# A change to a kernel

A Trainium2 kernel in raw Bass. Each change is traced through the code before it is run; then its result is given, and at the end why.

## The inputs

From the reference program:

~~~python
D_MODEL = 1024
BATCH = 1
SEQ = 256
DEPTH = 1
DEC_BATCH = 1
DEC_SEQ = 64
PAST_LEN = 512
CHUNK = 64
Q_BLOCK = 128
FOX_HD = 64
FOX_HEADS = (D_MODEL // 2) // FOX_HD
FOX_W = FOX_HEADS * FOX_HD
DIFF_HD = 64
DIFF_HEADS = (D_MODEL // 2) // (2 * DIFF_HD)
DIFF_W = DIFF_HEADS * 2 * DIFF_HD
MIX_WIDTH = FOX_W + DIFF_W
OFF_FQ = 0
OFF_FK = OFF_FQ + FOX_W
OFF_FV = OFF_FK + FOX_W
OFF_FF = OFF_FV + FOX_W
OFF_DQ = OFF_FF + FOX_HEADS
OFF_DK = OFF_DQ + DIFF_W
OFF_DV = OFF_DK + DIFF_W
IN_COLS = OFF_DV + DIFF_W
NUM_BUCKETS = 32
MAX_DISTANCE = 128
N_EXPERTS = 32
TOP_K = 4
D_FF = D_MODEL
SWIGLU_LIMIT = 7.0
SWIGLU_ALPHA = 1.702
PLE_DIM = 256
NORM_EPS = 1e-6
SUBLN_EPS = 1e-5
NEG_INF = -1e30
FORGET_BIAS_INIT = 2.0
kernel_name = "fox_diff_hybrid_moe_stream_step"
_drawn_inputs = setup_inputs
def setup_inputs(seed: int = 0) -> dict:
    key = jax.random.key(seed)
    ks = iter(jax.random.split(key, 40))
    f32 = jnp.float32
    def nrm(shape, scale=1.0):
        return jax.random.normal(next(ks), shape, f32) * scale
    inp = {}
    inp["x_prompt"] = nrm((BATCH, SEQ, D_MODEL))
    inp["x_sample"] = nrm((DEC_BATCH, DEC_SEQ, D_MODEL))
    inp["p_prompt"] = nrm((DEPTH, BATCH, SEQ, PLE_DIM))
    inp["p_sample"] = nrm((DEPTH, DEC_BATCH, DEC_SEQ, PLE_DIM))
    inp["cache_fox_k"] = nrm((DEPTH, DEC_BATCH, PAST_LEN, FOX_HEADS, FOX_HD))
    inp["cache_fox_v"] = nrm((DEPTH, DEC_BATCH, PAST_LEN, FOX_HEADS, FOX_HD))
    inp["cache_fox_logf"] = jax.nn.log_sigmoid(FORGET_BIAS_INIT + nrm((DEPTH, DEC_BATCH, PAST_LEN, FOX_HEADS)))
    inp["cache_diff_k"] = nrm((DEPTH, DEC_BATCH, PAST_LEN, DIFF_HEADS, 2, DIFF_HD))
    inp["cache_diff_v"] = nrm((DEPTH, DEC_BATCH, PAST_LEN, DIFF_HEADS, 2 * DIFF_HD))
    inp["g_mix"] = 1.0 + nrm((DEPTH, D_MODEL), 0.02)
    inp["w_in"] = nrm((DEPTH, D_MODEL, IN_COLS), D_MODEL ** -0.5)
    inp["b_forget"] = FORGET_BIAS_INIT + nrm((DEPTH, FOX_HEADS), 0.1)
    inp["diff_lambda"] = nrm((DEPTH, 4, DIFF_HD), 0.1)
    inp["diff_subln_g"] = 1.0 + nrm((DEPTH, 2 * DIFF_HD), 0.02)
    inp["rel_bias_table"] = nrm((NUM_BUCKETS, DIFF_HEADS), 0.1)
    inp["w_o"] = nrm((DEPTH, MIX_WIDTH, D_MODEL), MIX_WIDTH ** -0.5)
    inp["g_ffn"] = 1.0 + nrm((DEPTH, D_MODEL), 0.02)
    inp["w_router"] = nrm((DEPTH, D_MODEL, N_EXPERTS), D_MODEL ** -0.5)
    inp["b_router"] = nrm((DEPTH, N_EXPERTS), 0.01)
    inp["w_gate"] = nrm((DEPTH, N_EXPERTS, D_MODEL, D_FF), D_MODEL ** -0.5)
    inp["b_gate"] = nrm((DEPTH, N_EXPERTS, D_FF), 0.01)
    inp["w_up"] = nrm((DEPTH, N_EXPERTS, D_MODEL, D_FF), D_MODEL ** -0.5)
    inp["b_up"] = nrm((DEPTH, N_EXPERTS, D_FF), 0.01)
    inp["w_down"] = nrm((DEPTH, N_EXPERTS, D_FF, D_MODEL), D_FF ** -0.5)
    inp["b_down"] = nrm((DEPTH, N_EXPERTS, D_MODEL), 0.01)
    inp["g_ple"] = 1.0 + nrm((DEPTH, D_MODEL), 0.02)
    inp["w_ple_gate"] = nrm((DEPTH, D_MODEL, D_MODEL), D_MODEL ** -0.5)
    inp["w_ple_proj"] = nrm((DEPTH, PLE_DIM, D_MODEL), PLE_DIM ** -0.5)
    inp["g_final"] = 1.0 + nrm((D_MODEL,), 0.02)
    return inp
def setup_inputs(seed=0):
    import zlib
    import numpy as np
    out = dict(_drawn_inputs(seed))
    spreads = {}
    factors = {'b_gate': 8.0, 'b_up': 8.0, 'b_down': 8.0, 'g_ple': 44.966, 'g_final': 7.454}
    for name, (base, spread) in spreads.items():
        noise = np.random.default_rng([zlib.crc32(name.encode()), seed]).standard_normal(out[name].shape)
        drawn = base * np.exp(spread * noise) if base else spread * noise
        out[name] = jnp.asarray(drawn.astype(out[name].dtype))
    for name, factor in factors.items():
        out[name] = (out[name] * factor).astype(out[name].dtype)
    return out
~~~

## The kernel

This version passes the check below. Parts that the changes do not touch are left out, as marked.

~~~python
from contextlib import ExitStack
import itertools
import math
import numpy as np
import concourse.bass as bass
from concourse import mybir
F32 = mybir.dt.float32
BF16 = mybir.dt.bfloat16
I32 = mybir.dt.int32
U32 = mybir.dt.uint32
ALU = mybir.AluOpType
ACT = mybir.ActivationFunctionType
AXX = mybir.AxisListType.X
P = 128
D = 1024
DC = D // P
SEQ, DEC, PAST = 256, 64, 512
NTOK = SEQ + DEC
ROWS = [128, 128, 64]
COL = [64, 192, 0]
NT = 3
FH, HD = 8, 64
DH = 4
GW = 512
CHUNK = 64
OFF_FF = 3 * GW
NEG = -1e30
SCALE = 1.0 / math.sqrt(HD)
LAMBDA_INIT = 0.8 - 0.6 * math.exp(-0.3 * 0)
EPS, SUB_EPS = 1e-6, 1e-5
NE, TOPK = 32, 4
LIMIT, ALPHA = 7.0, 1.702
NB, MAXD = 32, 128
KEYS = PAST + NTOK
SLOTS = 64
RUNS = NTOK // SLOTS
EXTRA = NTOK * TOPK // (SLOTS + 1) + 1
STATIC = 4
DOUBLES = (6, 18)
ND = len(DOUBLES)
BASE = NE + ND
RIDERS = tuple(d + k + 1 for k, d in enumerate(DOUBLES))
ITEMS = BASE + EXTRA
COLS = ITEMS + 2
FAR = 4096
RING = 8
PPI = 6
GROUP = 4
LAST = (4, 5, 6, 7, 0, 1)
QC = 4
CHUNK_SLOTS = 8
SC = [(0, 128), (128, 384), (384, 960)]
SW = 960
BC = [(512, 640), (384, 640), (0, 576)]
BW = 640
def t5_ranges():
    nb, me = NB // 2, NB // 4
    rels = list(range(-(PAST + P - 1), P))
    out = []
    for rel in rels:
        n = abs(rel)
        nf = np.float32(max(n, me))
        large = me + int(np.float32(np.log(nf / np.float32(me)) / np.float32(math.log(MAXD / me))) * np.float32(nb - me))
        b = (nb if rel > 0 else 0) + (n if n < me else min(large, nb - 1))
        if out and out[-1][0] == b:
            out[-1][2] = rel
        else:
            out.append([b, rel, rel])
    return out, rels[0]
def build(nc, A, O):
    ctx = ExitStack()
    with ctx:
        def sb(name, shape, dt=F32):
            return ctx.enter_context(nc.sbuf_tensor(name, shape, dt))
        def sem(name):
            return ctx.enter_context(nc.semaphore(name))
        ps = ctx.enter_context(nc.psum_tensor("ps", [P, 8, 512], F32))
        psf = ps[:, :, :].rearrange("p b n -> p (b n)")
        ring = sb("ring", [P, RING, DC * 512])
        X = sb("X", [P, NT, D])
        H = sb("H", [P, NT, D])
        hT = sb("hT", [P, DC, NTOK])
        area = sb("area", [P, 9216])
        def piece4(slot):
            return ring[:, slot, :].rearrange("p (c n) -> p c n", c=QC)
        def piece(slot):
            return ring[:, slot, :].rearrange("p (c n) -> p c n", c=DC)
        qT = [area[:, x * 1280:(x + 1) * 1280].rearrange("p (m n) -> p m n", m=4) for x in range(2)]
        kT = [area[:, 2560 + x * 3328:2560 + (x + 1) * 3328].rearrange("p (m n) -> p m n", m=4) for x in range(2)]
        kcache = [ring[:, 5, x * 2048:(x + 1) * 2048].rearrange("p (t n) -> p t n", t=4) for x in range(2)]
        vnew = [ring[:, 5, x * 1536:(x + 1) * 1536].rearrange("p (t n) -> p t n", t=3) for x in range(2)]
        vcache = [ring[:, 6, x * 2048:(x + 1) * 2048].rearrange("p (t n) -> p t n", t=4) for x in range(2)]
        relb = ring[:, 7, 0:4 * BW].rearrange("p (h n) -> p h n", h=4)
        o = 4 * BW
        upto = ring[:, 7, o:o + 576]
        o += 576
        causal = ring[:, 7, o:o + BW]
        o += BW
        dlam = ring[:, 7, o:o + 256]
        S = ring[:, 1, 0:4 * SW].rearrange("p (b n) -> p b n", b=4)
        PTs = ring[:, 2, 0:1408].rearrange("p (b n) -> p b n", b=2)
        logs = ring[:, 2, 1408:1408 + 2 * KEYS].rearrange("p (b n) -> p b n", b=2)
        krow = [ring[:, 0, x * 1536:(x + 1) * 1536].rearrange("p (t n) -> p t n", t=3) for x in range(2)]
        CT = ring[0:FH, 5, 3072:3072 + KEYS]
        a = 0
        def cut(n):
            nonlocal a
            a += n
            return area[:, a - n:a]
        tokT = cut(GW).rearrange("p (c n s) -> p c n s", c=QC, n=2)
        actT = cut(GW).rearrange("p (c n s) -> p c n s", c=QC, n=2)
        tok_rows, gate, sig, up, act, yrow = [cut(GW) for _ in range(6)]
        past_rows = a
        bias32 = area[0:3 * NE, 0:3 * D]
        bparts = cut(3 * D // 2)[0:3 * NE, :].bitcast(BF16).rearrange("p (r n) -> p r n", r=3)
        sel = cut(SLOTS // 2)[0:3 * NE, :].bitcast(BF16)
        ident_e = cut(NE)[0:3 * NE, :]
        pick = cut(NT * SLOTS).rearrange("p (t n) -> p t n", t=NT)
        iota_s = cut(SLOTS)
        posm = cut(NT * NE).rearrange("p (t n) -> p t n", t=NT)
        slotv = cut(NT * NE).rearrange("p (t n) -> p t n", t=NT)
        place = cut(NT * NE).rearrange("p (t n) -> p t n", t=NT)
        slotc = cut(NT)
        iota_e = cut(NE)
        L = cut(NT * NE).rearrange("p (t n) -> p t n", t=NT)
        masks = cut(TOPK * NT * NE).rearrange("p (k t n) -> p k t n", k=TOPK, t=NT)
        mask = masks[:, TOPK - 1]
        first = cut(COLS)
        mask4 = cut(NT * P).rearrange("p (t n) -> p t n", t=NT)
        pair_of = cut(P)
        thr = cut(1)
        eid = cut(1)
        need = cut(1)
        rank = cut(1)
        pairs = cut(EXTRA)
        iota_x = cut(EXTRA)
        tabf = cut(COLS)
        tokT_2 = cut(GW).rearrange("p (c n s) -> p c n s", c=QC, n=2)
        score, order, swap = cut(NE), cut(NE), cut(NE)
        here, there = cut(NE), cut(NE)
        two = cut(8)
        moved = cut(4)
        row_of = cut(1)
        covered = cut(1)
        loadf = cut(COLS)
        wcol = cut(NT)
        wpart = cut(NT * TOPK).rearrange("p (t n) -> p t n", t=NT)
        prow = area[:, 9216 - NT * 256:9216].rearrange("p (t n) -> p t n", t=NT)
        assert a <= 9216 - NT * 256 and all(d % GROUP == GROUP - 2 for d in DOUBLES)
        ident = sb("ident", [P, P])
        below = sb("below", [P, P])
        ones = sb("ones", [P, P])
        grow = sb("grow", [24, P])
        gT = sb("gT", [P, 24])
        wff = sb("wff", [P, DC, FH])
        wr = sb("wr", [P, DC, NE])
        br = sb("br", [P, NE])
        bf = sb("bf", [P, FH])
        subg = sb("subg", [P, P])
        z = sb("z", [P, 4, NT * FH])
        LF = sb("LF", [P, NT, FH])
        LC = sb("LC", [P, 4, FH])
        cq = sb("cq", [P, NT, FH])
        tabT = sb("tabT", [DH, NB])
        ss = sb("ss", [P, 4, NT])
        half = sb("half", [P, 12])
        ssd = sb("ssd", [P, NT, DH])
        mx = sb("mx", [P, 16, NT])
        rs = sb("rs", [P, 16, NT])
        ri = sb("ri", [P, 16, NT])
        cc = sb("cc", [P, DH, NT])
        lam = sb("lam", [P, 4])
        top = sb("top", [P, NT, 8])
        topi = sb("topi", [P, NT, 8], U32)
        topf = sb("topf", [P, NT, 8])
        w4 = sb("w4", [P, NT, TOPK])
        wsum = sb("wsum", [P, 4, NT])
        tok4 = sb("tok4", [P, NT])
        rowtab = sb("rowtab", [P, COLS], U32)
        rowi = sb("rowi", [P, 1], U32)
        far = sb("far", [P, 1])
        gE = sb("gE", [P, 2, QC])
        itemtab = sb("itemtab", [1, COLS], I32)
        loadtab = sb("loadtab", [1, COLS], I32)
# ... lines 185 to 205 left out
        yscr = nc.dram_tensor("expert_rows", [NTOK * TOPK * 2, GW], F32, kind="Internal").ap()
        cscr = nc.dram_tensor("running_logs", [FH, KEYS], F32, kind="Internal").ap()
        rvec = nc.dram_tensor("rel_vector", [DH, 768], F32, kind="Internal").ap()
        rscr = nc.dram_tensor("rel_by_distance", [DH, P, 769], F32, kind="Internal").ap()
# ... lines 210 to 235 left out
        pick_ok, sel_ok, rows_ps, num_ps, rows_sb, rownum_ok = [sem(n) for n in ("pick_ok", "sel_ok", "rows_ps", "num_ps", "rows_sb", "rownum_ok")]
# ... lines 237 to 249 left out
        OFF_D = OFF_FF + FH
        OFF = {(1, "q"): OFF_D, (1, "k"): OFF_D + GW, (1, "v"): OFF_D + 2 * GW, (0, "q"): 0, (0, "k"): GW, (0, "v"): 2 * GW}
        PRODUCTS = [(1, "q", 0), (1, "k", 0),
# ... lines 253 to 259 left out
        BEFORE, EARLY = 2, 7
        FILL = [5, 2, 3, 3, 3, 2, 2, 0, 0]
        FILLED = [BEFORE + sum(FILL[:p]) for p in range(len(FILL) + 1)]
        assert FILLED[-1] == len(PRODUCTS)
        CHUNKS = [i for i, (x, kind, m) in enumerate(PRODUCTS) if kind != "v"]
        def product_bank(i):
            return (4, 7, 4, 7, 5, 6, 4)[i] if i < EARLY else 7
        def bank_before(i):
            return max([k for k in range(i) if product_bank(k) == product_bank(i)], default=None)
        def chunk(k):
            o = (k % CHUNK_SLOTS) * DC * P
            return chunks[:, o:o + DC * P].rearrange("p (c n) -> p c n", c=DC)
        def out_bank(i):
            return 6 + (i % 2 if i >= 8 else 0)
        def score_bank(u):
            return 2 * (u % 2)
        OUT_PRE = 10 * 16
# ... lines 277 to 279 left out
        UNITS = [(1, u // 2, u % 2) for u in range(8)] + [(0, h // 2, h % 2) for h in range(8)]
        OUTS = [(2 * i, 2 * i + 1) for i in range(DH)] + [(8 + h,) for h in range(FH)]
        OUT_OF = {u: i for i, us in enumerate(OUTS) for u in us}
        NU, NO = len(UNITS), len(OUTS)
        PAIRS = NU // 2
        LAST_FILL = 6
        def outs_of(p):
            return [i for i, us in enumerate(OUTS) if 0 <= p < PAIRS and us[0] // 2 == p]
        def lin(i, m, a=0):
            reg, c, step = i
            return c * m + a if reg is None else reg * (step * m) + (c * m + a)
        def item(i, d=0):
            return (i[0], i[1] + d, i[2])
        def at(c):
            return (None, c, 1)
        def slot_of(q):
            return q % RING
        TAIL = (0, 2, 1)
        def gate_bank(t):
            return (0, 2, 6)[t]
        SIDE = ((2, None, 5), (0, 0, 0), (0, 1, 1), (1, 0, 2), (1, 1, 5))
        def side_result(t, h):
            return ple_pair if h is None else hflat[:, t * D + h * GW:t * D + (h + 1) * GW]
        def side(t, h):
            if t < 2:
                return side_result(t, h)
            return ple_pair[0:DEC, :] if h == 0 else ple_low
        SIDE_BANKS = (5, 4)
        FIRST = at(0)
        G_BANK, U_BANK, Y_BANK, ROWS_BANK, TOK_BANK, ACT_BANK, TAB_BANK, NUM_BANK = range(8)
        POS_BANKS, COUNT_BANK = (5, 5, 3), 4
        def down(tile, n):
            return tile[n * SLOTS:(n + 1) * SLOTS, :]
        @block.sync
        def _(sp):
# ... lines 315 to 320 left out
            def load_chunk(k):
                x, kind, m = PRODUCTS[CHUNKS[k]]
                o = OFF[x, kind] + m * P
                sp.dma_start(chunk(k), w_in[:, :, o:o + P]).then_inc(wqk[k % CHUNK_SLOTS], 16)
            def load_values(x):
                sp.dma_start(wv, w_in[:, :, OFF[x, "v"]:OFF[x, "v"] + GW]).then_inc(wv_in, 16)
# ... lines 327 to 333 left out
            def load(e, s, slot):
                src = wexp[s // 2][bass.ds(e, 1), s % 2].rearrange("a p c n -> (a p) c n") if not isinstance(e, int) else wexp[s // 2][e, s % 2]
                sp.dma_start(piece4(slot), src).then_inc(wst[slot], 16)
            def load_logs(h):
                if h >= 2:
                    sp.wait_ge(s_sb, 2 * DH + h - 1)
                sp.dma_start(logs[:, h % 2, :], cscr[h:h + 1, :].to_broadcast([P, KEYS])).then_inc(logs_in[h % 2], 16)
# ... lines 341 to 372 left out
            for q in (3, 4):
                load(0, q, q)
            for q in range(RING, GROUP * PPI):
                sp.wait_ge(piece_used, q - RING + 1)
                load(q // PPI, q % PPI, slot_of(q))
            sp.wait_ge(items_ok, 1)
            def loaded(i):
                return sp.value_load(loadtab[0:1, bass.ds(lin(i, 1), 1)], min_val=0, max_val=NE - 1)
            def load_all(ld):
                e = loaded(ld)
                for s in range(PPI):
                    sp.wait_ge(piece_used, lin(ld, PPI, s + 1 - RING))
                    load(e, s, slot_of(ld[1] * PPI + s))
            with sp.Fori(1, NE // GROUP - 1) as j:
                for d in range(GROUP):
                    load_all((j, d, GROUP))
            for c in range(NE - GROUP, NE - 2):
                load_all(at(c))
            nl = sp.value_load(cnti[0:1, 0:1], min_val=NE - 1, max_val=NE + EXTRA - 1)
            with sp.Fori(NE - 2, nl + 1) as j:
                e = loaded((j, 0, 1))
                for s in range(PPI):
                    sp.wait_ge(piece_used, lin((j, 0, 1), PPI, s + 1 - PPI))
                    load(e, s, LAST[s])
            def rows_back(t):
                r = ROWS[t]
                src = yscr[2 * t * P * TOPK:2 * (t * P + r) * TOPK, :].rearrange("(p k h) n -> p k (h n)", k=TOPK, h=2)
                sp.wait_ge(piece_used, nl * PPI + (t + 1))
                for k in range(TOPK):
                    sp.dma_start(Yg[t][0:r, k, :], src[:, k, :]).then_inc(yg[t][k], 16)
# ... lines 403 to 416 left out
        def _(pool):
            g = nc.gpsimd
            n = 0
            def link(ins):
                nonlocal n
                n += 1
                ins.then_inc(pool_seq, 1)
                pool.wait_ge(pool_seq, n)
            def tri(tile, base, width, op, fill):
                return g.affine_select(out=tile, in_=tile, compare_op=op, fill=fill, base=base,
                                       pattern=[[1, width]], channel_multiplier=-1)
# ... lines 428 to 438 left out
            def power(tile, width, scale, eps, src_sem, src_n, dst_sem):
                pool.wait_ge(src_sem, src_n)
                link(g.tensor_scalar(tile, tile, scale, eps, ALU.mult, ALU.add))
                g.tensor_tensor(tile, tile, half[0:tile.shape[0], 0:width], ALU.pow).then_inc(dst_sem, 1)
            def norm_power(k, t):
                n = t if k < 2 else TAIL.index(t)
                power(ss[0:ROWS[t], k, t:t + 1], 1, 1.0 / D, EPS, sumsq, NT * k + n + 1, rstd_ok)
# ... lines 446 to 498 left out
            pool.sem_inc(yrow_free, 1)
            with pool.Fori(0, n1) as i:
                pool.wait_ge(rowi_ok, i + 1)
                pool.wait_ge(y_sb, i + 1)
# ... lines 503 to 512 left out
        def _(act_e):
            s = nc.scalar
            n = 0
            def link(ins):
                nonlocal n
                n += 1
                ins.then_inc(act_seq, 1)
                act_e.wait_ge(act_seq, n)
            for i, nm in enumerate(("g_mix", "g_ffn", "g_ple")):
                s.dma_start(grow[8 * i:8 * i + 8, :], A[nm][0].rearrange("(c p) -> c p", p=P)).then_inc(g_in, 16)
            with nc.allow_non_contiguous_dma(reason="128 table entries, transposed"):
                s.dma_start(tabT[:, :], A["rel_bias_table"].rearrange("b h -> h b")).then_inc(tab_in, 16)
            def squares(k, t):
                r = ROWS[t]
                out = H[0:r, t, :] if k < 2 else Yg[t][0:r, k - 2, :]
                s.activation(out, X[0:r, t, :], ACT.Square, accum_out=ss[0:r, k, t:t + 1]).then_inc(sumsq, 1)
            def evac_T(k, gi):
                for j, c in enumerate((4, 5, 6, 7, 0, 1, 2, 3)):
                    act_e.wait_ge(hT_ps, DC * k + j + 1)
                    s.activation(hT[:, c, :], ps[:, c, 0:NTOK], ACT.Copy, scale=gT[:, 8 * gi + c:8 * gi + c + 1]).then_inc(hT_sb, 1)
# ... lines 533 to 565 left out
            def evac_PT(i):
                act_e.wait_ge(pt_ps, i + 1)
                if i >= 2:
                    act_e.wait_ge(o_ps, i - 1)
                s.activation(PTs[:, i % 2, 0:384], ps[:, 4, 0:384], ACT.Copy)
                s.activation(PTs[:, i % 2, 384:640], ps[:, 5, 0:256], ACT.Copy)
                s.activation(PTs[0:64, i % 2, 640:704], ps[0:64, 5, 256:320], ACT.Copy).then_inc(pt_sb, 1)
            def evac_O(i):
                act_e.wait_ge(o_ps, i + 1)
                w, c0 = (P, GW + i * P) if i < DH else (HD, (i - DH) * HD)
                for t in range(NT):
                    r = ROWS[t]
                    u = OUTS[i][0]
                    last = s.activation(H[0:r, t, c0:c0 + w], ps[0:r, out_bank(i), t * P:t * P + w], ACT.Copy,
                                        scale=ri[0:r, u, t:t + 1])
                last.then_inc(o_sb, 1)
            def exponents(u):
                act_e.wait_ge(s_sb, u + 1)
                for t in range(NT):
                    r = ROWS[t]
                    v = S[0:r, u % 4, SC[t][0]:SC[t][1]]
                    last = s.activation(v, v, ACT.Exp, bias=mx[0:r, u, t:t + 1], accum_out=rs[0:r, u, t:t + 1])
                last.then_inc(exp_ok, 1)
# ... lines 589 to 620 left out
            def side_rows(n):
                t, h, b = SIDE[n]
                act_e.wait_ge(pj_ps, n + 1)
                s.activation(side_result(t, h), ps[:, b, :], ACT.Copy).then_inc(pj_sb, 1)
# ... lines 625 to 631 left out
            def token_rows(i):
                act_e.wait_ge(rows_ps, lin(i, 1, 1))
                s.activation(tok_rows, ps[:, ROWS_BANK, :], ACT.Copy).then_inc(rows_sb, 1)
            def gate_sigmoid(i):
                act_e.wait_ge(g_sb, lin(i, 1, 1))
                s.activation(sig, gate, ACT.Sigmoid, scale=ALPHA).then_inc(sig_ok, 1)
            def act_columns(i):
                act_e.wait_ge(actT_ps, lin(i, 1, 1))
                s.activation(actT.rearrange("p c n s -> p (c n s)"), ps[:, ACT_BANK, :], ACT.Copy).then_inc(actT_ok, 1)
            def down_rows(i):
                act_e.wait_ge(yrow_free, lin(i, 1, 1))
                s.activation(yrow, ps[:, Y_BANK, :], ACT.Copy).then_inc(y_sb, 1)
            def trip(i, ld=None):
                gate_sigmoid(i)
                token_rows(item(i, 1))
                act_columns(i)
                act_e.wait_ge(piece_used, lin(ld or i, PPI, 6))
                down_rows(i)
            def double(k):
                a, b = at(RIDERS[k] - 1), at(RIDERS[k])
                token_rows(b)
                gate_sigmoid(a)
                gate_sigmoid(b)
                act_columns(a)
                token_rows(item(b, 1))
                act_e.wait_ge(lane_ps, 3 * k + 3)
                down_rows(a)
                act_columns(b)
                act_e.wait_ge(piece_used, PPI * DOUBLES[k] + 6)
                down_rows(b)
            token_rows(FIRST)
# ... lines 663 to 666 left out
            n1 = nl + ND
            with act_e.Fori(0, DOUBLES[0] - 1) as j:
                trip((j, 1, 1))
            double(0)
            with act_e.Fori(DOUBLES[0], DOUBLES[1] - 1) as j:
                trip((j, 2, 1), (j, 1, 1))
            double(1)
            with act_e.Fori(DOUBLES[1], nl - 1) as j:
                trip((j, 3, 1), (j, 1, 1))
            last = (nl, ND, 1)
# ... lines 677 to 683 left out
            def evac_tile(t):
                r = ROWS[t]
                act_e.wait_ge(hT_ps, 2 * DC + TAIL.index(t) + 1)
                for c in range(4 if t == 0 else DC):
                    src = ps[:, 4 + c // 4, (c % 4) * P:(c % 4) * P + r]
                    ins = s.activation(tailT[:, c, COL[t]:COL[t] + r], src, ACT.Copy, scale=gT[:, 16 + c:17 + c])
                ins.then_inc(hT_sb, 1)
            def sigmoid(t, h):
                r = ROWS[t]
                n = TAIL.index(t)
                act_e.wait_ge(gt_ps, 2 * n + h + 1)
                if t < 2:
                    act_e.wait_ge(rstd_ok, 2 * NT + n + 1)
                src = ps[0:r, gate_bank(t) + h, :] if t < 2 else down(ps[:, gate_bank(t), :], h)
                s.activation(tsig[0:r, h * GW:(h + 1) * GW], src, ACT.Sigmoid, scale=ss[0:r, 2, t:t + 1] if t < 2 else 1.0).then_inc(tg_ok, 1)
            def tail_squares(k, t):
                act_e.wait_ge((x2_ok, x3_ok)[k - 2], TAIL.index(t) + 1)
                squares(k, t)
# ... lines 702 to 717 left out
        def _(pe):
            T = nc.tensor
            def mm(out, lhsT, rhs, first, last):
                return T.matmul(out, lhsT, rhs, start=first, stop=last)
# ... lines 722 to 724 left out
            def rows_to_T(k, order, guard):
                for c in order:
                    guard(c)
                    for t in range(NT):
                        r = ROWS[t]
                        last = T.transpose(ps[:, c, COL[t]:COL[t] + r], H[0:r, t, c * P:(c + 1) * P], ident[0:r, 0:r])
                    last.then_inc(hT_ps, 1)
            def cached_keys(x, guard):
                pe.wait_ge(kc_in[x], 16)
                for m in range(4):
                    guard(m)
                    for t in range(4):
                        last = T.transpose(ps[:, 4 * x + m, t * P:(t + 1) * P], kcache[x][:, t, m * P:(m + 1) * P], ident[:, :])
                    last.then_inc(kc_ps, 1)
# ... lines 739 to 813 left out
            def transpose_probs(i):
                pe.wait_ge(prob_ok, i + 1)
                if i >= 1:
                    pe.wait_ge(pt_sb, i)
                B = S[:, OUTS[i][0] % 4, :]
                for j in range(3):
                    T.transpose(ps[:, 4, j * P:(j + 1) * P], B[:, j * P:(j + 1) * P], ident[:, :])
                for j in range(4):
                    T.transpose(ps[:, 5, j * DEC:(j + 1) * DEC], B[0:DEC, 384 + j * P:384 + (j + 1) * P], ident[0:DEC, 0:DEC])
                T.transpose(ps[0:DEC, 5, 4 * DEC:5 * DEC], B[0:DEC, 896:960], ident[0:DEC, 0:DEC]).then_inc(pt_ps, 1)
            def values(i):
# ... lines 825 to 831 left out
                PT = PTs[:, i % 2, :]
# ... lines 833 to 838 left out
            def new_key_rows():
                pe.wait_ge(u_sb, len(PRODUCTS))
                pe.wait_ge(s_sb, NU)
                for g8 in range(8):
                    x, m = g8 // 4, g8 % 4
                    if g8 >= 4:
                        pe.wait_ge(kr_sb, 2 * (g8 - 3))
                    for t in range(NT):
                        r = ROWS[t]
                        last = T.transpose(ps[0:r, g8 % 4, t * P:(t + 1) * P], kT[x][:, m, PAST + COL[t]:PAST + COL[t] + r], ident[:, :])
                    last.then_inc(kr_ps, 1)
# ... lines 850 to 874 left out
            def project_out(t, h):
                r = ROWS[t]
                for c in range(DC):
                    last = mm(ps[0:r, 2 * t + h, :], hT[:, c, COL[t]:COL[t] + r], wout[h][:, c, :], c == 0, c == DC - 1)
                last.then_inc(wo_ps, 1)
            def project_out_sample():
                for c in range(DC):
                    for h in range(2):
                        last = mm(down(ps[:, 4, :], h), hT[:, c, 0:DEC], wout[h][:, c, :], c == 0, c == DC - 1)
                        if c == DC - 1:
                            last.then_inc(wo_ps, 1)
            def normed_to_T(t):
                r = ROWS[t]
                if t > 0:
                    pe.wait_ge(hn_sb, t)
                for c in range(DC):
                    pe.wait_ge(x1_ok, 2 * t + 1 + c // 4)
                    last = T.transpose(ps[:, 6 + c // 4, (c % 4) * P:(c % 4) * P + r], X[0:r, t, c * P:(c + 1) * P], ident[0:r, 0:r])
                last.then_inc(hn_ps, 1)
            def logits(t):
                r = ROWS[t]
                pe.wait_ge(hn_sb, t + 1)
                pe.wait_ge(x1_ok, t + 1)
                for c in range(DC):
                    last = mm(ps[0:r, t, 0:NE], hT[:, c, COL[t]:COL[t] + r], wr[:, c, :], c == 0, c == DC - 1)
                last.then_inc(lg_ps, 1)
            def side_columns():
                pe.wait_ge(tail_in[2], 32)
                for c in range(2):
                    for t in range(NT):
                        r = ROWS[t]
                        last = T.transpose(ps[:, SIDE_BANKS[c], COL[t]:COL[t] + r], prow[0:r, t, c * P:(c + 1) * P], ident[0:r, 0:r])
                last.then_inc(pT_ps, 1)
            def side_product(n):
                t, half_of, b = SIDE[n]
                r = ROWS[t]
                for c in range(2):
                    for h in range(2) if half_of is None else (half_of,):
                        out = down(ps[:, b, :], h) if half_of is None else ps[:, b, :]
                        last = mm(out, pT[:, c, COL[t]:COL[t] + r], wproj[:, c, h * GW:(h + 1) * GW], c == 0, c == 1)
                last.then_inc(pj_ps, 1)
# ... lines 916 to 936 left out
            def positions(t, t2):
                r = ROWS[t]
                pe.wait_ge(mask_ok, t2 + 1)
                return mm(ps[0:r, POS_BANKS[t], t * NE:(t + 1) * NE], (ones if t2 < t else below)[0:ROWS[t2], 0:r], mask[0:ROWS[t2], t2, :], t2 == 0, t2 == t)
            def counts(t):
                r = ROWS[t]
                pe.wait_ge(mask_ok, t + 1)
                return mm(ps[:, COUNT_BANK, NT * NE:NT * NE + 1], mask4[0:r, t, :], ones[0:r, 0:1], t == 0, t == NT - 1)
            pe.wait_ge(x1_ok, 2 * NT)
            pe.wait_ge(pj_sb, 1)
            for t, t2 in ((0, 0), (1, 0), (1, 1), (2, 0), (2, 1)):
                positions(t, t2)
            for t in range(NT):
                pe.wait_ge(mask_ok, t + 1)
                if t == 2:
                    counts(0)
                    counts(1)
                    positions(2, 2).then_inc(pos_ps, 1)
                last = mm(ps[:, TAB_BANK, 0:NE], ones[0:ROWS[t], :], mask[0:ROWS[t], t, :], t == 0, t == NT - 1)
            last.then_inc(tally_ps, 1)
            counts(2).then_inc(need_ps, 1)
            def gather(i):
                pe.wait_ge(pick_ok, lin(i, 1, 1))
                for t in range(NT):
                    r = ROWS[t]
                    for n in range(2):
                        last = mm(down(ps[:, ROWS_BANK, :], n), pick[0:r, t, :], H[0:r, t, n * GW:(n + 1) * GW], t == 0, t == NT - 1)
                last.then_inc(rows_ps, 1)
                for t in range(NT):
                    r = ROWS[t]
                    for n in range(2):
                        last = mm(down(ps[:, NUM_BANK, 0:1], n), pick[0:r, t, :], slotc[0:r, t:t + 1], t == 0, t == NT - 1)
                last.then_inc(num_ps, 1)
            def columns_of(rows, b):
                for c in range(QC):
                    last = T.transpose(ps[:, b, c * P:(c + 1) * P], rows[:, c::QC], ident[:, :])
                return last
            def tokens(i):
                pe.wait_ge(rows_sb, lin(i, 1, 1))
                columns_of(tok_rows, TOK_BANK).then_inc(tokT_ps, 1)
            def bias(r, b):
                for n in range(2):
                    mm(down(ps[:, b, :], n), sel, bparts[:, r, n * GW:(n + 1) * GW], True, False)
            def rows_of(ld, s, stat, b):
                w = piece4(slot_in(ld, s))
                for c in range(QC):
                    for n in range(2):
                        last = mm(down(ps[:, b, :], n), stat[:, c, s % 2, :], w[:, c, n * GW:(n + 1) * GW], False, s % 2 == 1 and c == QC - 1)
                return last
            def slot_in(ld, s):
                return LAST[s] if ld[2] == 1 and ld[0] is not None else slot_of(ld[1] * PPI + s)
            def wait_piece(ld, s):
                reg, c, step = ld
                if reg is None:
                    pe.wait_ge(wst[slot_in(ld, s)], 16 * ((c * PPI + s) // RING + 1))
                elif step == GROUP:
                    pe.wait_ge(wst[slot_in(ld, s)], reg * (16 * GROUP * PPI // RING) + 16 * ((c * PPI + s) // RING + 1))
                else:
                    pe.wait_ge(wst[LAST[s]], reg * 16 + 16 * (((NE - 2) * PPI + s) // RING + 1 + c - (NE - 2)))
            def product(ld, s, stat, b):
                wait_piece(ld, s)
                rows_of(ld, s, stat, b).then_inc(piece_used, 1)
            def trip(i, ld=None):
                ld = ld or i
                pe.wait_ge(tok_ok, lin(i, 1, 1))
                pe.wait_ge(sel_ok, lin(ld, 1, 1))
                bias(0, G_BANK)
                product(ld, 0, tokT, G_BANK)
                if i is FIRST:
                    tables()
                product(ld, 1, tokT, G_BANK)
                bias(1, U_BANK)
                product(ld, 2, tokT, U_BANK)
                product(ld, 3, tokT, U_BANK)
                if i is FIRST:
                    pe.wait_ge(pj_sb, 5)
                else:
                    pe.wait_ge(y_sb, lin(i, 1))
                bias(2, Y_BANK)
                gather(item(i, 1))
                pe.wait_ge(act_ok, lin(i, 1, 1))
                columns_of(act, ACT_BANK).then_inc(actT_ps, 1)
                tokens(item(i, 1))
                pe.wait_ge(actT_ok, lin(i, 1, 1))
                product(ld, 4, actT, Y_BANK)
                product(ld, 5, actT, Y_BANK)
            def double(k):
                a, b = at(RIDERS[k] - 1), at(RIDERS[k])
                ld = at(DOUBLES[k])
                pe.wait_ge(tok_ok, a[1] + 1)
                pe.wait_ge(sel_ok, ld[1] + 1)
                bias(0, G_BANK)
                wait_piece(ld, 0)
                rows_of(ld, 0, tokT, G_BANK)
                gather(b)
                wait_piece(ld, 1)
                rows_of(ld, 1, tokT, G_BANK).then_inc(lane_ps, 1)
                tokens(b)
                bias(0, TAB_BANK)
                bias(1, U_BANK)
                pe.wait_ge(tok_ok, b[1] + 1)
                product(ld, 0, tokT_2, TAB_BANK)
                product(ld, 1, tokT_2, TAB_BANK)
                wait_piece(ld, 2)
                rows_of(ld, 2, tokT, U_BANK)
                wait_piece(ld, 3)
                rows_of(ld, 3, tokT, U_BANK).then_inc(lane_ps, 1)
                pe.wait_ge(g_sb, a[1] + 1)
                bias(1, G_BANK)
                product(ld, 2, tokT_2, G_BANK)
                product(ld, 3, tokT_2, G_BANK)
                pe.wait_ge(y_sb, a[1])
                bias(2, Y_BANK)
                pe.wait_ge(act_ok, a[1] + 1)
                columns_of(act, ACT_BANK).then_inc(actT_ps, 1)
                gather(item(b, 1))
                pe.wait_ge(actT_ok, a[1] + 1)
                wait_piece(ld, 4)
                rows_of(ld, 4, actT, Y_BANK)
                wait_piece(ld, 5)
                rows_of(ld, 5, actT, Y_BANK).then_inc(lane_ps, 1)
                pe.wait_ge(act_ok, b[1] + 1)
                columns_of(act, ACT_BANK).then_inc(actT_ps, 1)
                pe.wait_ge(y_sb, a[1] + 1)
                bias(2, Y_BANK)
                tokens(item(b, 1))
                pe.wait_ge(actT_ok, b[1] + 1)
                product(ld, 4, actT, Y_BANK)
                product(ld, 5, actT, Y_BANK)
            def tables():
                pe.wait_ge(pair_ok, 1)
                mm(ps[0:1, TAB_BANK, 128:128 + EXTRA], eid, pairs, True, True)
                mm(ps[:, TAB_BANK, 160:160 + EXTRA], pair_of, pairs, True, True).then_inc(table_ps, 1)
            side_product(3)
            pe.wait_ge(rows_ok, 2 * NT)
            gather(FIRST)
            side_product(4)
            pe.wait_ge(need_ok, 1)
            mm(ps[:, TAB_BANK, 100:101], below[:, :], need, True, True)
            mm(ps[0:1, TAB_BANK, 101:102], need, ones[:, 0:1], True, True).then_inc(rank_ps, 1)
            tokens(FIRST)
            pe.wait_ge(bias_part, 1)
            pe.wait_ge(pj_sb, 4)
            trip(FIRST)
            pe.wait_ge(items_ok, 1)
            nl = pe.value_load(cnti[0:1, 0:1], min_val=NE - 1, max_val=NE + EXTRA - 1)
            n1 = nl + ND
            for c in range(1, DOUBLES[0]):
                trip(at(c))
            double(0)
            trip(at(DOUBLES[0] + 2), at(DOUBLES[0] + 1))
            with pe.Fori(2, DOUBLES[1] // GROUP) as j:
                for d in range(GROUP):
                    trip((j, d + 1, GROUP), (j, d, GROUP))
            for c in range(DOUBLES[1] // GROUP * GROUP, DOUBLES[1]):
                trip(at(c + 1), at(c))
            double(1)
            trip(at(DOUBLES[1] + 3), at(DOUBLES[1] + 1))
            with pe.Fori(DOUBLES[1] // GROUP + 1, NE // GROUP - 1) as j:
                for d in range(GROUP):
                    trip((j, d + 2, GROUP), (j, d, GROUP))
            for c in range(NE - GROUP, NE - 2):
                trip(at(c + 2), at(c))
            with pe.Fori(NE - 2, nl) as j:
                trip((j, 2, 1), (j, 0, 1))
            def returned(t):
                r = ROWS[t]
                for h in range(2):
                    out = ps[:, (0, 6)[t] + h, :] if t < 2 else down(ps[:, Y_BANK, :], h)
                    last = mm(out, down(pickT, h)[:, COL[t]:COL[t] + r], down(yrow, h), True, True)
                last.then_inc(ret_ps, 1)
            def tile_to_T(t):
                r = ROWS[t]
                if t < 2:
                    pe.wait_ge(x2_ok, TAIL.index(t) + 1)
                else:
                    pe.wait_ge(rows_ok, 2 * NT + 1)
                rows = X[0:r, t, :] if t < 2 else rows2[0:r, :]
                for c in range(DC):
                    last = T.transpose(ps[:, 4 + c // 4, (c % 4) * P:(c % 4) * P + r], rows[:, c * P:(c + 1) * P], ident[0:r, 0:r])
                last.then_inc(hT_ps, 1)
            more = pe.value_load(cnti[0:1, 1:2], min_val=0, max_val=EXTRA)
            last_i, last_ld = (more, NE - 1 + ND, 1), (more, NE - 1, 1)
            pe.wait_ge(tok_ok, lin(last_i, 1, 1))
            pe.wait_ge(sel_ok, lin(last_ld, 1, 1))
            bias(0, G_BANK)
            product(last_ld, 0, tokT, G_BANK)
            pe.wait_ge(pickw_ok, 1)
            for t in range(NT):
                r = ROWS[t]
                for n in range(2):
                    last = mm(down(ps[:, TAB_BANK, COL[t]:COL[t] + r], n), pick[0:r, t, :], ident[0:r, 0:r], True, True)
            last.then_inc(pickT_ps, 1)
            product(last_ld, 1, tokT, G_BANK)
            bias(1, U_BANK)
            product(last_ld, 2, tokT, U_BANK)
            product(last_ld, 3, tokT, U_BANK)
            pe.wait_ge(y_sb, lin(last_i, 1))
            bias(2, Y_BANK)
            pe.wait_ge(act_ok, lin(last_i, 1, 1))
            columns_of(act, ACT_BANK).then_inc(actT_ps, 1)
            pe.wait_ge(actT_ok, lin(last_i, 1, 1))
            product(last_ld, 4, actT, Y_BANK)
            product(last_ld, 5, actT, Y_BANK)
            pe.wait_ge(pickT_sb, 1)
            pe.wait_ge(y_sb, lin(last_i, 1, 1))
            for t in range(NT):
                returned(t)
            def gate_half(t, h):
                r = ROWS[t]
                for c in range(DC):
                    if t == 0 and c == 4:
                        pe.wait_ge(dT_ok, 1)
                    last = mm(ps[0:r, gate_bank(t) + h, :], tailT[:, c, COL[t]:COL[t] + r], wple[:, c, h * GW:(h + 1) * GW], c == 0, c == DC - 1)
                last.then_inc(gt_ps, 1)
            tile_to_T(0)
            pe.wait_ge(hT_sb, 2 * DC + 1)
            pe.wait_ge(wple_in[0], 16)
            gate_half(0, 0)
            tile_to_T(2)
            pe.wait_ge(wple_in[1], 16)
            gate_half(0, 1)
            pe.wait_ge(hT_sb, 2 * DC + 2)
            for c in range(DC):
                if c == 4:
                    tile_to_T(1)
                for h in range(2):
                    last = mm(down(ps[:, gate_bank(2), :], h), tailT[:, c, 0:DEC], wple[:, c, h * GW:(h + 1) * GW], c == 0, c == DC - 1)
                    if c == DC - 1:
                        last.then_inc(gt_ps, 1)
            pe.wait_ge(hT_sb, 2 * DC + 3)
            gate_half(1, 0)
            gate_half(1, 1)
        @block.vector
        def _(dve):
            V = nc.vector
            n = 0
            def link(ins):
                nonlocal n
                n += 1
                ins.then_inc(dve_seq, 1)
                dve.wait_ge(dve_seq, n)
            def scaled_rows(k, t):
                r = ROWS[t]
                dve.wait_ge(rstd_ok, NT * k + t + 1)
                return V.tensor_scalar(H[0:r, t, :], X[0:r, t, :], ss[0:r, k, t:t + 1], None, ALU.mult)
            V.memset(z[:, 0, :], 0.0)
            V.memset(LF[:, :, :], 0.0)
            dve.wait_ge(gT_ps, 1)
            V.tensor_copy(gT[:, :], ps[:, 7, 0:24]).then_inc(gT_sb, 1)
            for t in range(NT):
                scaled_rows(0, t).then_inc(rows_ok, 1)
            for g8 in range(8):
                dve.wait_ge(kc_ps, g8 + 1)
                V.tensor_copy(kT[g8 // 4][:, g8 % 4, 0:PAST], ps[:, g8, :]).then_inc(kc_sb, 1)
            dve.wait_ge(small_in, 16 * 6)
            dve.wait_ge(ff_ps, 1)
            zz = z[:, 0, :].rearrange("p (t h) -> p t h", t=NT)
            for t in range(NT):
                r = ROWS[t]
                ins = V.tensor_tensor(zz[0:r, t, :], ps[0:r, 6, t * FH:(t + 1) * FH], bf[0:r, :], ALU.add)
            link(ins)
            V.scalar_tensor_tensor(z[:, 1, :], z[:, 0, :], -1.0, z[:, 0, :], ALU.mult, ALU.max).then_inc(zabs, 1)
            dve.wait_ge(lse, 1)
            V.scalar_tensor_tensor(LF[:, :, :].rearrange("p t h -> p (t h)"), z[:, 0, :], 0.0, z[:, 3, :], ALU.min, ALU.subtract).then_inc(lf_ok, 1)
            for i in range(2):
                ins = V.tensor_tensor(dlam[:, 128 * i:128 * i + 64], dlam[:, 128 * i:128 * i + 64], dlam[:, 128 * i + 64:128 * i + 128], ALU.mult)
            link(ins)
            V.tensor_reduce(lam[:, 0:2], dlam.rearrange("p (a n) -> p a n", a=2)[:, :, 0:64], AXX, ALU.add).then_inc(zabs, 1)
            dve.wait_ge(ct_ps, 1)
            V.tensor_copy(CT[:, 0:PAST], ps[0:FH, 5, :])
            V.tensor_copy(CT[:, PAST:KEYS], ps[0:FH, 6, 0:NTOK])
            V.tensor_copy(cq[:, 0:2, :].rearrange("p t h -> p (t h)"), ps[:, 6, NTOK:NTOK + 2 * FH])
            V.tensor_copy(cq[0:DEC, 2, :], ps[0:DEC, 6, NTOK + 2 * FH:NTOK + 3 * FH]).then_inc(ct_sb, 1)
            dve.wait_ge(lse, 2)
            link(V.tensor_tensor(lam[:, 0:1], lam[:, 3:4], lam[:, 2:3], ALU.subtract))
            link(V.tensor_scalar(lam[:, 1:2], lam[:, 0:1], -LAMBDA_INIT, None, ALU.add))
            link(V.tensor_scalar(subg[:, :], subg[:, :], 1.0 - LAMBDA_INIT, None, ALU.mult))
            dve.wait_ge(rel_in, 16)
            link(V.memset(relb[0:CHUNK, :, 576:640], NEG))
            def new_key_rows():
                for g8 in range(8):
                    x, m = g8 // 4, g8 % 4
                    dve.wait_ge(kr_ps, g8 + 1)
                    V.tensor_copy(krow[x][:, 0:2, m * P:(m + 1) * P],
                                  ps[:, g8 % 4, 0:2 * P].rearrange("p (t n) -> p t n", t=2)).then_inc(kr_sb, 1)
                    V.tensor_copy(krow[x][0:DEC, 2, m * P:(m + 1) * P], ps[0:DEC, g8 % 4, 2 * P:3 * P]).then_inc(kr_sb, 1)
            def scores(u):
                x, m, hb = UNITS[u]
                dve.wait_ge(s_ps, u + 1)
                if u >= 4:
                    dve.wait_ge(pt_ps, OUT_OF[u - 4] + 1)
                o = 512 * score_bank(u)
                h = u - 2 * DH
                if x == 0:
                    dve.wait_ge(logs_in[h % 2], 16 * (h // 2 + 1))
                for t in range(NT):
# ... lines 1234 to 1312 left out
            def add_out(t, h):
                r = ROWS[t]
                dve.wait_ge(wo_ps, 2 * t + h + 1)
                src = ps[0:r, 2 * t + h, :] if t < 2 else down(ps[:, 4, :], h)
                V.tensor_tensor(X[0:r, t, h * GW:(h + 1) * GW], src, X[0:r, t, h * GW:(h + 1) * GW], ALU.add).then_inc(x1_ok, 1)
            def normed_T(t):
                r = ROWS[t]
                dve.wait_ge(hn_ps, t + 1)
                V.tensor_tensor(hT[:, :, COL[t]:COL[t] + r], psf[:, 6 * 512:8 * 512].rearrange("p (c n) -> p c n", n=P)[:, :, 0:r],
                                gT[:, 8:16].unsqueeze(2).to_broadcast([P, DC, r]), ALU.mult).then_inc(hn_sb, 1)
# ... lines 1323 to 1371 left out
            def picks(i, e):
                V.tensor_copy(slotc, slotv[:, :, bass.ds(e, 1)].rearrange("p t a -> p (t a)"))
                for t in range(NT):
                    r = ROWS[t]
                    ins = V.tensor_scalar(pick[0:r, t, :], iota_s[0:r, :], posm[0:r, t, bass.ds(e, 1)], first[0:r, bass.ds(lin(i, 1), 1)],
                                          ALU.subtract, ALU.is_equal)
                ins.then_inc(pick_ok, 1)
            def selected(e):
                V.tensor_copy(sel, ident_e[:, bass.ds(e, 1)].to_broadcast([3 * NE, SLOTS])).then_inc(sel_ok, 1)
            def row_table(i):
                dve.wait_ge(num_ps, lin(i, 1, 1))
                V.tensor_scalar(rowtab[:, bass.ds(lin(i, 1), 1)], ps[:, NUM_BANK, 0:1], 2.0, far[:, 0:1], ALU.mult, ALU.add).then_inc(rownum_ok, 1)
            def token_columns(i, tokT=tokT):
                dve.wait_ge(tokT_ps, lin(i, 1, 1))
                g = gE[:, :, :].rearrange("p h c -> p c h").unsqueeze(3).to_broadcast([P, QC, 2, SLOTS])
                V.tensor_tensor(tokT, ps[:, TOK_BANK, :].rearrange("p (c n s) -> p c n s", c=QC, n=2), g, ALU.mult).then_inc(tok_ok, 1)
            def expert_of(i):
                return i[1] if i[0] is None and i[1] < STATIC else dve.value_load(itemtab[0:1, bass.ds(lin(i, 1), 1)], min_val=0, max_val=NE - 1)
            def gate_rows(i, b):
                V.tensor_scalar(gate, ps[:, b, :], LIMIT, None, ALU.min).then_inc(g_sb, 1)
                dve.wait_ge(sig_ok, lin(i, 1, 1))
                V.tensor_tensor(gate, gate, sig, ALU.mult)
            def act_rows(i, b):
                V.tensor_scalar(up, ps[:, b, :], LIMIT, -LIMIT, ALU.min, ALU.max).then_inc(up_sb, 1)
                dve.wait_ge(up_sb, lin(i, 1, 1))
                V.scalar_tensor_tensor(act, up, 1.0, gate, ALU.add, ALU.mult).then_inc(act_ok, 1)
            def row_numbers(i):
                dve.wait_ge(yrow_free, lin(i, 1, 1))
                V.tensor_copy(rowi[:, 0:1], rowtab[:, bass.ds(lin(i, 1), 1)]).then_inc(rowi_ok, 1)
            def trip(i, ld=None):
                ld = ld or i
                dve.wait_ge(piece_used, lin(ld, PPI, 2))
                gate_rows(i, G_BANK)
                dve.wait_ge(piece_used, lin(ld, PPI, 4))
                act_rows(i, U_BANK)
                row_table(item(i, 1))
                picks(item(i, 2), expert_of(item(i, 2)))
                selected(expert_of(item(i, 1)))
                token_columns(item(i, 1))
                row_numbers(i)
            def double(k):
                a, b = at(RIDERS[k] - 1), at(RIDERS[k])
                after = item(b, 1)
                row_table(b)
                picks(after, expert_of(after))
                dve.wait_ge(lane_ps, 3 * k + 1)
                V.tensor_scalar(gate, ps[:, G_BANK, :], LIMIT, None, ALU.min).then_inc(g_sb, 1)
                token_columns(b, tokT_2)
                dve.wait_ge(sig_ok, a[1] + 1)
                V.tensor_tensor(gate, gate, sig, ALU.mult)
                dve.wait_ge(lane_ps, 3 * k + 2)
                act_rows(a, U_BANK)
                row_numbers(a)
                dve.wait_ge(act_ok, a[1] + 1)
                dve.wait_ge(piece_used, PPI * DOUBLES[k] + 2)
                gate_rows(b, TAB_BANK)
                dve.wait_ge(piece_used, PPI * DOUBLES[k] + 4)
                dve.wait_ge(actT_ps, a[1] + 1)
                act_rows(b, G_BANK)
                row_table(after)
                picks(item(after, 1), expert_of(item(after, 1)))
                token_columns(after)
                selected(expert_of(after))
                row_numbers(b)
            picks(FIRST, 0)
            selected(0)
            def exchange(place, e):
                V.tensor_scalar(swap, iota_e, float(place), None, ALU.is_equal)
                V.tensor_scalar(there, order, e, None, ALU.is_equal)
                V.tensor_scalar(moved[:, 0:1], order[:, place:place + 1], -1.0, e, ALU.mult, ALU.add)
                link(V.tensor_scalar(moved[:, 1:2], order[:, place:place + 1], e, None, ALU.subtract))
                link(V.scalar_tensor_tensor(here, swap, moved[:, 0:1], order, ALU.mult, ALU.add))
                link(V.scalar_tensor_tensor(order, there, moved[:, 1:2], here, ALU.mult, ALU.add))
# ... lines 1445 to 1465 left out
            for k in range(ND):
                exchange(DOUBLES[k], two[:, k:k + 1])
            V.tensor_copy(tabf[0:1, BASE:ITEMS], ps[0:1, TAB_BANK, 128:128 + EXTRA])
            V.tensor_copy(loadf[0:1, NE:NE + EXTRA], ps[0:1, TAB_BANK, 128:128 + EXTRA])
            V.memset(tabf[0:1, ITEMS:COLS], 0.0)
            V.memset(loadf[0:1, NE + EXTRA:COLS], 0.0)
            V.tensor_copy(loadf[0:1, 0:NE], order[0:1, :])
            starts = (0,) + tuple(d + 1 for d in DOUBLES) + (NE,)
            for k in range(ND + 1):
                lo, hi = starts[k], starts[k + 1]
# ... lines 1476 to 1492 left out
            n0 = n
            with dve.Fori(0, DOUBLES[0] - 1) as j:
                trip((j, 1, 1))
            double(0)
            with dve.Fori(DOUBLES[0], DOUBLES[1] - 1) as j:
                trip((j, 2, 1), (j, 1, 1))
            double(1)
            with dve.Fori(DOUBLES[1], nl - 1) as j:
                trip((j, 3, 1), (j, 1, 1))
            last, last_ld = (nl, ND, 1), (nl, 0, 1)
# ... lines 1503 to 1524 left out
            def tlink(ins):
                nonlocal cnt_tail
                cnt_tail += 1
                ins.then_inc(dve_seq, 1)
                dve.wait_ge(dve_seq, n0 + cnt_tail)
            def combine(t):
                r = ROWS[t]
                for k in range(TOPK):
                    dve.wait_ge(yg[t][k], 16)
                    ins = V.scalar_tensor_tensor(X[0:r, t, :], Yg[t][0:r, k, :], w4[0:r, t, k:k + 1], X[0:r, t, :], ALU.mult, ALU.add)
                    if k < TOPK - 1:
                        tlink(ins)
                return ins
            def add_returned(t):
                r = ROWS[t]
                dve.wait_ge(ret_ps, t + 1)
                for h in range(2):
                    src = ps[0:r, (0, 6)[t] + h, :] if t < 2 else down(ps[:, Y_BANK, :], h)
                    ins = V.tensor_tensor(X[0:r, t, h * GW:(h + 1) * GW], src, X[0:r, t, h * GW:(h + 1) * GW], ALU.add)
                return ins
            def close(t):
                r = ROWS[t]
                dve.wait_ge(rstd_ok, 3 * NT + TAIL.index(t) + 1)
                V.scalar_tensor_tensor(H[0:r, t, :], X[0:r, t, :], ss[0:r, 3, t:t + 1], gfin[0:r, :], ALU.mult, ALU.mult).then_inc(rows_ok, 1)
            def side_gate(t, h):
                r = ROWS[t]
                c = slice(h * GW, (h + 1) * GW)
                dve.wait_ge(tg_ok, 2 * TAIL.index(t) + h + 1)
                tlink(V.tensor_tensor(tsig[0:r, c], side(t, h), tsig[0:r, c], ALU.mult))
                return V.tensor_tensor(X[0:r, t, c], tsig[0:r, c], X[0:r, t, c], ALU.add)
# ... lines 1555 to 1577 left out
RE = {"cache_fox_k": "a b (t p) h d -> p (a b t) (h d)", "cache_fox_v": "a b (t p) h d -> p (a b t) (h d)",
      "cache_diff_k": "a b (t p) h m d -> p (a b t) (h m d)", "cache_diff_v": "a b (t p) h d -> p (a b t) (h d)"}
_INS = ["x_prompt", "x_sample", "p_prompt", "p_sample", "cache_fox_k", "cache_fox_v", "cache_fox_logf", "cache_diff_k",
# ... lines 1581 to 1583 left out
_OUTS = [("y_prompt", (1, SEQ, D)), ("y_sample", (1, DEC, D)),
# ... lines 1585 to 1588 left out
_SHAPES = {"fk": (FH, HD), "fv": (FH, HD), "dk": (DH, 2, HD), "dv": (DH, 2 * HD)}
def kernel(**inputs):
    import concourse.bacc as bacc
    from concourse.bass_utils import run_bass_kernel_spmd as run
    nc = bacc.Bacc("TRN2", target_bir_lowering=False, num_devices=1)
    arrays, ins, outs = {}, {}, {}
    for name in _INS:
        arr = np.ascontiguousarray(inputs[name])
        arrays["in_" + name] = arr
        ins[name] = nc.dram_tensor("in_" + name, arr.shape, F32, kind="ExternalInput").ap()
    for name, shape in _OUTS:
        outs[name] = nc.dram_tensor("out_" + name, shape, F32, kind="ExternalOutput").ap()
# ... lines 1601 to 1610 left out
~~~

## The check

Each version is built for the chip and then run in the instruction-level simulator with its race detector on. The run must end, and the outputs must be finite and agree with the reference within bounds. A version can fail by a data race, a semaphore race, a deadlock, NaN or inf, wrong values, a read of memory that it has not written, or a refusal by the build. The simulator fills memory that was never written with NaN and refuses most reads of bytes that still belong to an earlier tile.

## Change 1, to the kernel above

~~~diff
--- before.py
+++ after.py
@@ -36,7 +36,7 @@
 RUNS = NTOK // SLOTS
 EXTRA = NTOK * TOPK // (SLOTS + 1) + 1
 STATIC = 4
-DOUBLES = (6, 18)
+DOUBLES = (10, 22)
 ND = len(DOUBLES)
 BASE = NE + ND
 RIDERS = tuple(d + k + 1 for k, d in enumerate(DOUBLES))
@@ -1085,7 +1085,7 @@
                 trip(at(c))
             double(0)
             trip(at(DOUBLES[0] + 2), at(DOUBLES[0] + 1))
-            with pe.Fori(2, DOUBLES[1] // GROUP) as j:
+            with pe.Fori(DOUBLES[0] // GROUP + 1, DOUBLES[1] // GROUP) as j:
                 for d in range(GROUP):
                     trip((j, d + 1, GROUP), (j, d, GROUP))
             for c in range(DOUBLES[1] // GROUP * GROUP, DOUBLES[1]):
~~~

### Trace

1. The diff, hunk by hunk.
 - Hunk 1: `DOUBLES` goes from (6, 18) to (10, 22). Derived: `ND` = 2 and `BASE` = 34 unchanged, `RIDERS` = (11, 24) instead of (7, 20). It touches the loop bounds on PE, ACT and DVE, the `exchange` places, `starts`, and the constants in the `piece_used` and `lane_ps` waits.
 - Hunk 2: the PE loop after `double(0)` starts at `DOUBLES[0] // GROUP + 1` = 3 instead of 2. It touches item and load numbers and the `wst` wait values.

2. Build assertion: `all(d % GROUP == GROUP - 2 for d in DOUBLES)`. 10 % 4 = 2 and 22 % 4 = 2. No table width changes, since `COLS` depends on `ND`. Closed.

3. Does PE run every item and load exactly once?
 - `trip(FIRST)` is 0/0, then `range(1, 10)` gives items and loads 1..9.
 - `double(0)`: items 10 and 11, load 10. `trip(at(12), at(11))` follows.
 - Fori(3, 5): j=3 gives items 13..16 on loads 12..15; j=4 gives items 17..20 on loads 16..19.
 - `range(20, 22)`: items 21, 22 on loads 20, 21.
 - `double(1)`: items 23, 24 on load 22. `trip(at(25), at(23))`.
 - Fori(6, 7): items 26..29 on loads 24..27. Then items 30, 31 on loads 28, 29, and Fori(30, nl) gives item j+2 on load j.
 No gap or repeat. Had the start stayed 2, loads 8..11 would repeat; `DOUBLES[0] // GROUP + 1` closes that.

4. Do ACT and DVE keep the same numbering? `Fori(0, DOUBLES[0] - 1)` runs j=0..8, `trip((j, 1, 1))`, items 1..9. `double(0)` is 10, 11. `Fori(10, 21)` gives items 12..22 on loads 11..21. `double(1)` is 23, 24. `Fori(22, nl - 1)` begins at item 25, load 23. With nl at its minimum 31, the last j is 29: item 32, load 30. PE's last trip from Fori(30, 31) is also item 32, load 30. They agree.

5. Do loader slots and counts match?
 - Expert place 10 is loaded by SP at j=2, d=2: slots `slot_of(12+s)`, that is 4,5,6,7,0,1. PE uses `slot_of(60+s)`, also 4,5,6,7,0,1.
 - PE waits `16*((60+s)//8+1)`: 128 for s=0..3, 144 for s=4,5. Slot 4 has held pieces 4,12,...,60, eight loads, 128. It matches.
 - Place 22: piece 132, slot 4, seventeen loads, 272; `132//8+1` = 17.
 - The Fori at j=3, d=0: 3*48 + 16 = 160 on slot 0; piece 72 is the tenth load of slot 0, 160.
 SP waits on `piece_used` by load number, and a double increments it six times in total (two `product` calls per matrix pair), so the refill wait keeps its meaning.

6. Could a weight slot be overwritten between lanes in a double? First-lane `rows_of` does not increment `piece_used`; second-lane `product` does, after the first lane on TensorE. The Trainium skill states matmuls start and complete in program order, so the second lane's increment covers the first lane's reads. Closed.

7. Semaphores across the doubles.
 - `sel_ok`: DVE has `selected(0)` plus trips 0..9, making 11; `double(0)` on PE wants `ld[1] + 1` = 11. Its `selected(expert_of(after))` makes 12, wanted by load 11. For load 22: 1 plus trips on loads 0..9, one double, trips on loads 11..21 gives 23; wanted 23.
 - `piece_used` on DVE: `PPI * 10 + 2` = 62, `+4` = 64; ACT waits 66. Ten earlier loads gave 60. For 22: 134, 136, 138 over 132.
 - `lane_ps`: 3k+1..3k+3 depends on k only.

8. Is `sel` replaced while lane b still needs it? `selected(expert_of(after))` follows `token_columns(after)`, which waits `tokT_ps`; PE issues `tokens(item(b, 1))` after the last `bias(2, Y_BANK)`. In-order matmul completion closes the read.

9. Does the table agree with the loads? `exchange(10, ...)` and `exchange(22, ...)` use the same constant, and `starts` = (0, 11, 23, 32). Places 10 and 22 lie after `STATIC` = 4 and after the 24 preloaded pieces (experts 0..3), so neither exchange position was already fetched. If the second chosen expert was displaced by the first exchange, `there` compares against the updated `order`, so it is still found. The lines that choose `two` and fill the ranges and `first` are left out; the visible ones are written in `DOUBLES` and `ND`.

10. Dynamic tail: SP's `LAST` ring and its waits start at load 30; place 22 is inside the grouped part (4..27). The final item is `nl + ND`, unaffected.

11. Weighing: nothing found. The riskiest new access is the PE read of places 10 and 22 from ring slots 4..1, closed by the `wst` values 128/144 and 272/288 and by the new loop start of 3. A hard-coded position in an unprinted table line is the remaining doubt. The forecast is a pass.

Verdict before the run: it passes the check (chance of passing: 91 in 100).

### Result

The version passed the check.

## Why change 1 passed

A near version failed with a data race:

~~~text
RaceCondition: Single-core race (core 0)
READ(area) without proper synchronization with prior op WRITE(area) which is DVE instruction #581, but this READ is only synchronized with DVE instructions through #575.
Prior Instruction I-5931 : DVE TensorCopy out=[dt.bfloat16@area_set+11264:[[18432, 96], [1, 64]]] in=[dt.float32@area_set:R[DVE_tmp_5936][[9216, 96], [0, 64]]]  update:S[sel_ok]++1
[cut]
~~~

From that version to this one:

~~~diff
--- before.py
+++ after.py
@@ -1086,5 +1086,5 @@
             double(0)
             trip(at(DOUBLES[0] + 2), at(DOUBLES[0] + 1))
-            with pe.Fori(2, DOUBLES[1] // GROUP) as j:
+            with pe.Fori(DOUBLES[0] // GROUP + 1, DOUBLES[1] // GROUP) as j:
                 for d in range(GROUP):
                     trip((j, d + 1, GROUP), (j, d, GROUP))
~~~

The easiest place to break is PE's loop after `double(0)`. It must continue at load 12, because `trip(at(DOUBLES[0] + 2), at(DOUBLES[0] + 1))` has just run item 12 on load 11. `pe.Fori(DOUBLES[0] // GROUP + 1, ...)` starts at j=3, so `trip((j, d + 1, GROUP), (j, d, GROUP))` begins with item 13 on load 12. Its `pe.wait_ge(sel_ok, lin(ld, 1, 1))` asks for 13, the increment of DVE's next `selected`.

The near version starts at 2, so PE repeats items 9 to 12 on loads 8 to 11. The first repeat waits for `sel_ok` 9, although 12 was already reached, and orders nothing new.

The message's write is `sel`: bf16 offset 11264 is float 5632, which is 1024 + 3072 + 1536, and it updates `sel_ok`. From `act_rows`'s final write, the following DVE instructions are `row_table`, the `slotc` copy, three picks and the `sel` copy: six, matching #575 to #581. PE's last relevant wait was `act_ok`. The cut message omits the reader; likely it is `bias(0, G_BANK)` in the first repeat. The deciding rule comes from code and message: before PE reads `sel`, one of its waits must cover the DVE write, and in the first repeat neither `sel_ok` 9 nor any other wait did.

On a chip. No chip run of this version is shown, and a pass in the simulator leaves that open.

The trace in hindsight. The forecast was right. Step 3 decided it: it walked PE's items and loads through the last `Fori`, and foresaw that with a start of 2 "loads 8..11 would repeat". Steps 4, 5 and 7 support it with DVE and ACT numbering, the slot waits 128/144 and 272, and `sel_ok` 11, 12 and 23; all recount correctly. One detail of step 1 is false: it lists the `lane_ps` waits among the constants that the hunk touches, but they are `3 * k + 1` to `3 * k + 3` and do not contain `DOUBLES`, as step 7 itself says. It did not affect the verdict. Step 3 did not name the stale `sel_ok` wait through which the repetition shows first; the near run supplies that. Step 9 rests partly on left-out lines, the choice of `two` and the filling of `first`. The pass settles its doubt about a hard-coded position for the checked inputs in the simulator only.

To carry over. When a change moves the special trips of an unrolled loop shared by several engines, list each engine's item and load numbers around them, and check that the start of each loop that resumes after such a trip moved too if it is written as a literal. A repeated earlier trip, on semaphores that only rise, waits for counts that its engine has already waited for, and so orders nothing new.
